# A change to a kernel

A Trainium2 kernel in Tile. Each change is traced through the code before it is run; then its result is given, and at the end why.

## The inputs

From the reference program:

~~~python
D_MODEL = 1024
BATCH = 1
SEQ = 2048
DEPTH = 1
N_META = 16
D_SSD = D_MODEL
SSD_HEAD_DIM = 64
SSD_HEADS = D_SSD // SSD_HEAD_DIM
SSD_GROUPS = 4
SSD_STATE = 128
SSD_CONV_K = 4
SSD_CHUNK = 128
SSD_CONV_DIM = D_SSD + 2 * SSD_GROUPS * SSD_STATE
GLA_HEADS = 4
GLA_DK = D_MODEL // 2
GLA_DV = D_MODEL
GLA_HEAD_K = GLA_DK // GLA_HEADS
GLA_HEAD_V = GLA_DV // GLA_HEADS
GLA_GATE_RANK = 16
GLA_GATE_TEMP = 16.0
GLA_CHUNK = 64
N_BRANCH = 2
D_BRANCH = D_MODEL
IN_WIDTHS = (
    D_SSD,
    SSD_CONV_DIM,
    SSD_HEADS,
    GLA_DK,
    GLA_DK,
    GLA_DV,
    GLA_DV,
    GLA_GATE_RANK,
    N_BRANCH * D_MODEL,
)
N_IN = sum(IN_WIDTHS)
EPS = 1e-6
kernel_name = "hybrid_ssd_gla_gated_merge"
_drawn_inputs = setup_inputs
def setup_inputs(seed: int = 0) -> dict:
    key = jax.random.key(seed)
    ks = jax.random.split(key, 16)
    f32 = jnp.float32
    nrm = jax.random.normal
    x = nrm(ks[0], (BATCH, SEQ, D_MODEL), f32)
    meta_tokens = nrm(ks[1], (N_META, D_MODEL), f32)
    norm_w = 1.0 + 0.02 * nrm(ks[2], (DEPTH, D_MODEL), f32)
    w_in = nrm(ks[3], (DEPTH, D_MODEL, N_IN), f32) * D_MODEL ** -0.5
    conv_w = nrm(ks[4], (DEPTH, SSD_CONV_K, SSD_CONV_DIM), f32) * SSD_CONV_K ** -0.5
    conv_b = 0.02 * nrm(ks[5], (DEPTH, SSD_CONV_DIM), f32)
    dt_init = jnp.exp(jax.random.uniform(ks[6], (DEPTH, SSD_HEADS), f32,
                                         minval=math.log(1e-3), maxval=math.log(1e-1)))
    dt_bias = dt_init + jnp.log(-jnp.expm1(-dt_init))
    a_log = jnp.log(jax.random.uniform(ks[7], (DEPTH, SSD_HEADS), f32, minval=1.0, maxval=16.0))
    d_skip = 1.0 + 0.1 * nrm(ks[8], (DEPTH, SSD_HEADS), f32)
    ssd_norm_w = 1.0 + 0.02 * nrm(ks[9], (DEPTH, D_SSD), f32)
    gla_gate_w2 = nrm(ks[10], (DEPTH, GLA_GATE_RANK, GLA_DK), f32) * GLA_GATE_RANK ** -0.5
    gla_gate_b = 0.5 * nrm(ks[11], (DEPTH, GLA_DK), f32)
    gla_norm_w = 1.0 + 0.02 * nrm(ks[12], (DEPTH, GLA_HEAD_V), f32)
    w_branch = nrm(ks[13], (DEPTH, N_BRANCH, D_BRANCH, D_MODEL), f32) * D_BRANCH ** -0.5
    w_out = nrm(ks[14], (DEPTH, D_MODEL, D_MODEL), f32) * D_MODEL ** -0.5
    final_norm_w = 1.0 + 0.02 * nrm(ks[15], (D_MODEL,), f32)
    return {"x": x, "meta_tokens": meta_tokens, "norm_w": norm_w, "w_in": w_in,
            "conv_w": conv_w, "conv_b": conv_b, "dt_bias": dt_bias, "a_log": a_log,
            "d_skip": d_skip, "ssd_norm_w": ssd_norm_w, "gla_gate_w2": gla_gate_w2,
            "gla_gate_b": gla_gate_b, "gla_norm_w": gla_norm_w, "w_branch": w_branch,
            "w_out": w_out, "final_norm_w": final_norm_w}
def setup_inputs(seed=0):
    import zlib
    import numpy as np
    out = dict(_drawn_inputs(seed))
    spreads = {}
    factors = {'norm_w': 3.013,
     'conv_b': 19.448,
     'ssd_norm_w': 200.0,
     'gla_norm_w': 106.192,
     'final_norm_w': 23.433,
     'd_skip': 62.073}
    for name, (base, spread) in spreads.items():
        noise = np.random.default_rng([zlib.crc32(name.encode()), seed]).standard_normal(out[name].shape)
        drawn = base * np.exp(spread * noise) if base else spread * noise
        out[name] = __import__('jax').numpy.asarray(drawn.astype(out[name].dtype))
    for name, factor in factors.items():
        out[name] = (out[name] * factor).astype(out[name].dtype)
    return out
~~~

## The kernel

This version passes the check below. Parts that the changes do not touch are left out, as marked.

~~~python
from contextlib import ExitStack, nullcontext
import concourse.bass as bass
import concourse.tile as tile
from concourse import mybir
from concourse._compat import with_exitstack
F32 = mybir.dt.float32
F32R = mybir.dt.float32r
BF16 = mybir.dt.bfloat16
U8 = mybir.dt.uint8
AF = mybir.ActivationFunctionType
ALU = mybir.AluOpType
P = 128
D = 1024
KT = 8
META = 16
BLK = 512
NCH = BLK // P
SG = 4
GH = 4
NH = 16
EPS = 1e-6
NWR = 4
NSQ = 5
NT4 = 5
NACT = 8
NC1 = 6
SPINS = (28, 3, 5)
LEVELS = (64, 32, 16, 8, 4, 2)
NMSK = len(LEVELS) + 1
QSCALE = 128.0 ** -0.5
ITEMP = 1.0 / 16.0
T_SSD = 0
T_GLA = 16
T_GATE = 32
@with_exitstack
def trunk_kernel(ctx: ExitStack, tc: tile.TileContext, xm, xmt, w_feat, w_tok, w_zm, w_br, w_o,
# ... lines 37 to 41 left out
    def mk(pool, shape, dt, tag, **kw):
        cnt[0] += 1
        return pool.tile(shape, dt, tag=tag, name=f"{tag}_{cnt[0]}", **kw)
    base = ctx.enter_context(tc.tile_pool(name="base", bufs=1))
    wdram = ctx.enter_context(tc.tile_pool(name="wdram", bufs=1, space=bass.MemoryType.DRAM))
    dpool = ctx.enter_context(tc.tile_pool(name="dpool", bufs=2, space=bass.MemoryType.DRAM))
    mhalf = base.tile([P, 4], F32, name="mhalf")
    cst = base.tile([P, 4, P], F32, name="cst")
    hgw = base.tile([P, 2], F32, name="hgw")
    end_ot = base.tile([P, NCH, 256], F32, name="end_ot")
    end_gs = [base.tile([P, BLK], F32, name=f"end_g{j}") for j in range(2)]
    nc.vector.memset(mhalf, -0.5)
    def left(name):
        return wdram.tile([P, BLK], F32, tag=name, name=name, bufs=1)
    u_left = [[left(f"u_{b}_{kt}") for kt in range(KT)] for b in range(nblk)]
    y_left = [[[left(f"y{n}_{b}_{kt}") for kt in range(KT)] for b in range(nblk)] for n in range(2)]
    HB = BLK // 2
    UNIT = 2 * BLK
# ... lines 60 to 78 left out
    def late_store(dst, src, lag=1):
        stores.setdefault(step_no[0] + lag, []).append((dst, src))
    def new_sums(name):
        return [[wdram.tile([P, 2, BLK], F32, tag=f"{name}_t{i}_{j}", name=f"{name}_t{i}_{j}", bufs=1)
                 for j in range(4)] for i in range(2)]
    def braw_u(s):
        return lambda k, t: u_left[2 * s + t][k]
    def braw_y(n, s):
        return lambda k, t: y_left[n][2 * s + t][k]
    def braw_o(k, t):
        return w_o[t, :, k * BLK:(k + 1) * BLK]
# ... lines 90 to 102 left out
    outer = ctx.enter_context(tc.tile_pool(name="outer", bufs=1))
    first = ExitStack()
    early = first.enter_context(tc.tile_pool(name="early", bufs=2))
    upools = [outer, first.enter_context(tc.tile_pool(name="upool1", bufs=1))]
    wpool = first.enter_context(tc.tile_pool(name="wpool", bufs=3))
    bpool = first.enter_context(tc.tile_pool(name="bpool", bufs=1))
    wk = first.enter_context(tc.tile_pool(name="wk", bufs=2))
    sm = first.enter_context(tc.tile_pool(name="sm", bufs=4))
    const = first.enter_context(tc.tile_pool(name="const", bufs=1))
    pj = first.enter_context(tc.tile_pool(name="pj", bufs=3, space=bass.MemoryType.PSUM))
    pt = first.enter_context(tc.tile_pool(name="pt", bufs=3, space=bass.MemoryType.PSUM))
    pc = first.enter_context(tc.tile_pool(name="pc", bufs=2, space=bass.MemoryType.PSUM))
    def bank(pool, tag):
        return mk(pool, [P, 512], F32, tag)
    ident = cst[:, 0, :]
    tri = cst[:, 1, :]
    tris = cst[:, 2:4, :]
    pv = const.tile([P, 118], F32, name="pv")
# ... lines 121 to 127 left out
    ones_r = const.tile([P, P], F32R, name="ones_r")
    ones = ones_r.bitcast(F32)
    ones_t = mk(wk, [P, P], F32, "bt")
    nc.vector.memset(ones_t, 1.0)
    nc.scalar.activation(ones_r, ones_t, AF.Copy)
    spin_bank = mk(pc, [P, 512], F32, "pc")
    def spin(n):
        for _ in range(n):
            nc.tensor.matmul(spin_bank[:, :P], ones_t, ones_t, start=True, stop=True)
    s_ssd = const.tile([P, SG, 256], F32, name="s_ssd")
    s_gla = const.tile([P, GH, 256], F32, name="s_gla")
    tails = const.tile([P, 16, 3], F32, name="tails")
# ... lines 140 to 142 left out
    def load_w(key, src, low=None):
        if key in early_w:
            return early_w.pop(key)
        n = src.shape[-1]
        raw = None if key in kept else mk(early, [P, 512], F32, "wr", bufs=NWR)[:, :n]
        hl = mk(wpool, [P, 2, 512], F32R, "whl", bufs=4)[:, :, :n]
        if raw is None:
            nc.sync.dma_start(hl.bitcast(F32), kept[key])
        else:
# ... lines 152 to 156 left out
            def low_part():
                (nc.gpsimd if low is None else nc.vector).tensor_tensor(hl[:, 1], raw, hl[:, 0].bitcast(F32),
                                                                        op=ALU.subtract)
                unsaved.append((kept[key], hl.bitcast(F32)))
            kept[key] = wdram.tile([P, 2, n], F32, tag="k_" + key, name="k_" + key, bufs=1)
# ... lines 162 to 166 left out
    def save(n):
        while len(unsaved) > n:
            nc.sync.dma_start(*unsaved.pop(0))
    def accum(ps, stat, mov, first, last, **kw):
        (sh, sl), (mh, ml) = stat, mov
        nc.tensor.matmul(ps, sh, mh, start=first, stop=False, **kw)
        nc.tensor.matmul(ps, sh, ml, start=False, stop=False, **kw)
        nc.tensor.matmul(ps, sl, mh, start=False, stop=last, **kw)
    def proj_feat(key, src, segs, moving, halves=range(2), pss=None):
        pss = pss or [bank(pj, "pj") for _ in segs]
        for half in halves:
            h, lo = load_w(f"{key}_{half}", src[:, half * 512:(half + 1) * 512])
            for k4 in range(4):
                kt = half * 4 + k4
                cs = slice(k4 * P, (k4 + 1) * P)
                for ps, (a, n) in zip(pss, segs):
                    accum(ps[:, :n], (h[:, cs], lo[:, cs]), moving(kt, a, n), kt == 0, kt == KT - 1)
        return pss
# ... lines 185 to 205 left out
    def halves_of(pool, tag):
        bks = [bank(pool, tag) for _ in range(2)]
        return bks, [(i // 2, bks[i // 2][:, i % 2 * 256:(i % 2 + 1) * 256]) for i in range(4)]
    def rstd_of(ssq, n, scale):
        r = mk(sm, [P, 4], F32, "rstd")
        nc.vector.tensor_scalar(r[:, :n], ssq, scale, EPS, op0=ALU.mult, op1=ALU.add)
        nc.gpsimd.tensor_tensor(r[:, :n], r[:, :n], mhalf[:, :n], op=ALU.pow)
        return r
    def split(h, lo, src):
        nc.scalar.activation(h, src, AF.Copy)
        nc.vector.tensor_tensor(lo, src, h.bitcast(F32), op=ALU.subtract)
    u_stores = []
    u_pools_taken = []
    def u_pair(tt):
        pair = mk(upools[len(u_pools_taken) % 2], [P, 2, KT * (META + BLK)], F32R, "u")[:, :, :KT * tt]
        u_pools_taken.append(tt)
        return [pair[:, i].rearrange("p (k t) -> p k t", k=KT) for i in range(2)]
    def scale_u(kt, xk, rbc):
        nc.vector.scalar_tensor_tensor(xk, xk, norm_w[:, kt:kt + 1], rbc, op0=ALU.mult, op1=ALU.mult)
    def to_u(b, kt, xk, uh, ul):
        m0 = 0 if b else META
        nc.scalar.activation(uh[:, kt, :m0 + BLK], xk, AF.Copy)
        if b:
            nc.scalar.dma_start(u_left[b][kt], xk[:, m0:])
        else:
            u_stores.append((u_left[b][kt], xk[:, m0:]))
        nc.vector.tensor_tensor(ul[:, kt, :m0 + BLK], xk, uh[:, kt, :m0 + BLK].bitcast(F32), op=ALU.subtract)
    def first_u():
        tt = META + BLK
        uh, ul = u_pair(tt)
        xs = []
        for kt in range(KT):
            xs.append(mk(wk, [P, META + BLK], F32, "act", bufs=NACT))
            (nc.scalar if kt % 2 else nc.sync).dma_start(xs[kt], xmt[:, kt, :tt])
        nc.sync.dma_start(cst[:, :2], cf32[:, :2])
        nc.sync.dma_start(pv, pvec)
        sq = [mk(wk, [P, 2, META + BLK], F32, "tok4", bufs=NT4) for _ in range(KT // 2)]
        total = sq[0][:, 0]
        rest = sq[-1][:, 1]
        for kt in range(KT):
            nc.scalar.activation(sq[kt // 2][:, kt % 2], xs[kt], AF.Square)
            if 0 < kt < KT - 1:
                nc.vector.tensor_tensor(total, total, sq[kt // 2][:, kt % 2], op=ALU.add)
        lows, got = [], {}
        for q in range(4):
# ... lines 251 to 254 left out
        ps = bank(pt, "pt")
# ... lines 256 to 260 left out
        spin(SPINS[1])
        r = mk(sm, [P, n], F32, "rs5", bufs=1)
        nc.vector.tensor_scalar(r, ps[:, :2 * n].rearrange("p (i two) -> p i two", two=2)[:, :, 0], 1.0 / D, EPS,
                                op0=ALU.mult, op1=ALU.add)
        nc.gpsimd.tensor_tensor(r, r, mhalf[:, 0:1].to_broadcast([P, n]), op=ALU.pow)
        for low_part in lows:
            low_part()
        rb, rm = bank(pt, "pt"), bank(pt, "pt")
        for c in range(NCH):
            nc.tensor.matmul(rb[:, c * P:(c + 1) * P], r[:, c:c + 1].to_broadcast([P, P]), ident,
                             start=True, stop=True)
        nc.tensor.matmul(rm[:, :META], r[:META, NCH:].to_broadcast([META, P]), ident[:META, :META],
                         start=True, stop=True)
        spin(SPINS[2])
        for kt in range(2):
            scale_u(kt, xs[kt][:, META:], rb)
            scale_u(kt, xs[kt][:, :META], rm[:, :META])
        rbc = mk(early, [P, 3 + META + BLK], F32, "cin")[:, :tt]
        for kt in range(KT):
            if 2 <= kt + 1 < KT:
# ... lines 281 to 286 left out
    def load_u(b):
        row0 = META + b * BLK
        uh, ul = u_pair(BLK)
        def fetch(src):
            xt = mk(early, [P, META + BLK], F32, "acc", bufs=4)[:, :BLK]
            nc.sync.dma_start(xt, src)
            return xt
        def fetch_rows(c):
            r0 = row0 + c * P
            return [fetch(xm[r0:r0 + P, i * BLK:(i + 1) * BLK]) for i in range(2)]
        def rows_rstd(xts, n):
            ss = mk(sm, [P, 1], F32, "ss")
            s2 = mk(sm, [P, 2], F32, "ss2")
            for i, xt in enumerate(xts):
                nc.scalar.activation(xt, xt, AF.Square, accum_out=s2[:, i:i + 1])
            nc.vector.tensor_tensor(ss, s2[:, 0:1], s2[:, 1:2], op=ALU.add)
            r = mk(sm, [P, 1], F32, "rs1")
            nc.vector.tensor_scalar(r[:n], ss[:n], 1.0 / D, EPS, op0=ALU.mult, op1=ALU.add)
            nc.gpsimd.tensor_tensor(r[:n], r[:n], mhalf[:n, 0:1], op=ALU.pow)
            return r
# ... lines 307 to 314 left out
        for c in range(NCH):
            nc.tensor.matmul(rb[:, c * P:(c + 1) * P], rs[c].to_broadcast([P, P]), ident, start=True, stop=True)
        rbc = mk(early, [P, 3 + META + BLK], F32, "cin")[:, :BLK]
        nc.scalar.activation(rbc, rb, AF.Copy)
        cols = [fetch(xmt[:, kt, row0:row0 + BLK]) for kt in range(2)]
# ... lines 320 to 329 left out
    def fetch_u(b):
        next_u[b] = yield from load_u(b)
    with tc.manual_schedule(engines={mybir.EngineType.Activation, mybir.EngineType.DVE,
# ... lines 333 to 335 left out
        hv = const.tile([P, 2, NH], F32, name="hv")
        nc.sync.dma_start(hv, hvec)
        hcw = const.tile([P, 16, 4], F32, name="hcw")
        nc.vector.tensor_scalar(hcw, conv_w, 0.5, None, op0=ALU.mult)
        hcb = const.tile([P, 16], F32, name="hcb")
        nc.vector.tensor_scalar(hcb, conv_b, 0.5, None, op0=ALU.mult)
        hsw = const.tile([P, 8], F32, name="hsw")
        nc.vector.tensor_scalar(hsw, ssd_w, 0.5, None, op0=ALU.mult)
        nc.vector.tensor_scalar(hgw, gla_w, 0.5, None, op0=ALU.mult)
        nega = const.tile([P, NH], F32, name="nega")
        nc.scalar.activation(nega, hv[:, 1], AF.Exp)
        nc.vector.tensor_scalar(nega, nega, -1.0, None, op0=ALU.mult)
        w2r = mk(early, [P, META + BLK], F32, "acc", bufs=4)[:48, :512]
        for i in range(3):
            nc.sync.dma_start(w2r[16 * i:16 * i + 16, :], gw2)
        w2 = const.tile([48, 512], F32R, name="w2")
        nc.scalar.activation(w2, w2r, AF.Copy)
        nc.vector.tensor_tensor(w2[32:48], w2r[32:48], w2[32:48].bitcast(F32), op=ALU.subtract)
        msk = const.tile([P, NMSK, P], U8, name="msk")
        mstg = mk(wk, [P, D], F32, "tok4", bufs=NT4)[:, :NMSK * P]
        nc.sync.dma_start(mstg, cmsk)
        nc.vector.tensor_copy(msk.rearrange("p l t -> p (l t)"), mstg)
    class Block:
        pass
    def new_block(b, u):
        o = Block()
        o.b, o.u = b, u
        o.m0 = META if b == 0 else 0
        o.tt = o.m0 + BLK
        o.segs_all = [(0, o.tt // 2), (o.tt // 2, o.tt // 2)] if b == 0 else [(0, BLK)]
        o.segs_real = [(o.m0, BLK)]
        o.starts = [o.m0 + c * P for c in range(NCH)]
        o.chunks = ([(0, META)] if o.m0 else []) + [(a, P) for a in o.starts]
        o.ci0 = 1 if o.m0 else 0
        o.nck = len(o.chunks)
        for nm in ("tkd", "tkc", "ntc", "wde", "ecu", "dec"):
            setattr(o, nm, mk(bpool, [P, 5, NH], F32, nm, bufs=1))
        o.cumd = mk(dpool, [NH, BLK], F32, "cumd")
        o.g_all = mk(bpool, [P, GH, META + BLK], F32, "g_all")
        o.both = None
        if o.m0:
            o.both = mk(early, [P, KT, 2 * META], F32R, "both", bufs=1)
            for i in range(2):
                nc.gpsimd.tensor_copy(o.both[:, :, i * META:(i + 1) * META], u[i][:, :, :META].bitcast(F32))
        o.alr = mk(bpool, [P, 5, 48], F32, "alr")
        o.mov = lambda kt, a, n: tuple(t[:, kt, a:a + n] for t in u)
        return o
    def dt_chain(o, psd):
        m0, nck, ci0 = o.m0, o.nck, o.ci0
        tkd, tkc, wde, ecu, dec = o.tkd, o.tkc, o.wde, o.ecu, o.dec
        def t80(tag):
            return mk(sm, [P, 5, NH], F32, tag, bufs=1)[:, :nck]
        x = t80("dx")
        for i in range(nck):
            nc.vector.tensor_tensor(x[:, i], psd[i][:, 256:272], hv[:, 0], op=ALU.add)
            nc.scalar.activation(
                o.alr[:, i].rearrange("p (r c) -> p r c", c=16),
                psd[i][:, 272:288].unsqueeze(1).to_broadcast([P, 3, 16]), AF.Copy)
        e = t80("de")
        nc.scalar.activation(e, x, AF.Abs)
        nc.scalar.activation(e, e, AF.Exp, scale=-1.0)
        w1 = t80("dw")
        nc.vector.tensor_scalar(w1, e, 1.0, None, op0=ALU.add)
        ln = t80("dl")
        nc.scalar.activation(ln, w1, AF.Ln)
        nc.vector.scalar_tensor_tensor(e, w1, 1.0, e, op0=ALU.subtract, op1=ALU.subtract)
        nc.vector.tensor_tensor(ln, ln, e, op=ALU.subtract)
        dt = tkd[:, :nck]
        nc.vector.scalar_tensor_tensor(dt, x, 0.0, ln, op0=ALU.max, op1=ALU.add)
        nc.vector.tensor_tensor(x, dt, nega.unsqueeze(1).to_broadcast([P, nck, NH]), op=ALU.mult)
        yield
        ps = bank(pt, "pt")
        nc.tensor.matmul(ps[:, :nck * NH], tri, x.rearrange("p c h -> p (c h)"), start=True, stop=True)
        nc.vector.tensor_copy(tkc[:, :nck].rearrange("p c h -> p (c h)"), ps[:, :nck * NH])
        nc.vector.tensor_scalar(o.ntc[:, :nck], tkc[:, :nck], -1.0, None, op0=ALU.mult)
        ps = bank(pt, "pt")
        if m0:
            nc.tensor.matmul(ps[:, :NH], ones[:META], x[:META, 0], start=True, stop=True)
        nc.tensor.matmul(ps[:, ci0 * NH:nck * NH], ones, x[:, ci0:].rearrange("p c h -> p (c h)"),
                         start=True, stop=True)
        psv = ps[:, :nck * NH].rearrange("p (c h) -> p c h", h=NH)
        nc.scalar.activation(dec[:, :nck], psv, AF.Exp)
        nc.vector.tensor_tensor(wde[:, :nck], psv, tkc[:, :nck], op=ALU.subtract)
        nc.vector.tensor_scalar(wde[:, :nck], wde[:, :nck], 0.0, None, op0=ALU.min)
        nc.scalar.activation(wde[:, :nck], wde[:, :nck], AF.Exp)
        nc.vector.tensor_tensor(wde[:, :nck], wde[:, :nck], dt, op=ALU.mult)
        nc.scalar.activation(ecu[:, :nck], tkc[:, :nck], AF.Exp)
        yield
        ps = bank(pt, "pt")
        for c in range(NCH):
            nc.tensor.transpose(ps[:NH, c * P:(c + 1) * P], tkc[:, ci0 + c], ident)
        cr = mk(early, [P, 3 + META + BLK], F32, "cin")[:NH, :BLK]
        nc.scalar.activation(cr, ps[:NH], AF.Copy)
        nc.scalar.dma_start(o.cumd, cr)
    def gates(o):
        m0, tt, chunks, g_all = o.m0, o.tt, o.chunks, o.g_all
        ast = mk(wk, [P, META + BLK], F32R, "act", bufs=NACT)[:48, :tt]
        for a, n in ([(0, META), (m0, BLK)] if m0 else [(0, BLK)]):
            ps = bank(pt, "pt")
            for i, (ca, cn) in enumerate(chunks):
                if a <= ca < a + n:
                    nc.tensor.transpose(ps[:48, ca - a:ca - a + cn], o.alr[:cn, i], ident[:cn, :cn])
            nc.scalar.activation(ast[:, a:a + n], ps[:48, :n], AF.Copy)
            nc.vector.tensor_tensor(ast[:32, a:a + n], ps[:32, :n], ast[:32, a:a + n].bitcast(F32),
                                    op=ALU.subtract)
            nc.scalar.activation(ast[:16, a:a + n], ps[:16, :n], AF.Copy)
        yield
        for h2 in range(0, GH, 2):
            gmt = mk(wk, [P, 2, META + BLK], F32, "tok4", bufs=NT4)
            for h in (h2, h2 + 1):
                gm = gmt[:, h % 2, :tt]
                gb = gate_b[:, h:h + 1]
                for i, (a, n) in enumerate(o.segs_all):
                    ps = bank(*((pt, "pt") if i else (pj, "pj")))
                    nc.tensor.matmul(ps[:, :n], w2[:, h * P:(h + 1) * P], ast[:, a:a + n],
                                     start=True, stop=True)
                    nc.vector.tensor_scalar(gm[:, a:a + n], ps[:, :n], gb, 0.0, op0=ALU.add, op1=ALU.min)
                    nc.scalar.activation(g_all[:, h, a:a + n], ps[:, :n], AF.Abs, bias=gb)
            ga = g_all[:, h2:h2 + 2, :tt]
            nc.scalar.activation(ga, ga, AF.Exp, scale=-1.0)
            nc.scalar.activation(ga, ga, AF.Ln, bias=1.0)
            yield
            for h in (h2, h2 + 1):
                nc.vector.tensor_tensor(gmt[:, h % 2, :tt], gmt[:, h % 2, :tt], g_all[:, h, :tt], op=ALU.subtract)
                for a, n in chunks:
                    nc.vector.tensor_tensor_scan(g_all[:, h, a:a + n], ones[:, :n], gmt[:, h % 2, a:a + n], 0.0,
                                                 op0=ALU.mult, op1=ALU.add)
                yield
    def ssd_proj(o, g):
        m0, tt = o.m0, o.tt
        feats = []
        zs = mk(wk, [P, NCH, 256], F32, "tok4", bufs=NT4)
        if g == 0:
            pss = [bank(*pl) for pl in [(pj, "pj")] * 3 + [(pt, "pt")] + ([(pc, "pc")] if m0 else [])]
            yield from proj_tok("zm", w_zm, o.u, o.starts + [0] * o.ci0, list(enumerate(pss)), 288, 1, 256)
            begin(dt_chain(o, pss[NCH:] + pss[:NCH]))
            done = [(ps[:, :256], zs[:, c]) for c, ps in enumerate(pss[:NCH])]
        else:
            pss, places = halves_of(pj, "pj")
            yield from proj_tok(f"z{g}", w_tok[g], o.u, o.starts, places)
            done = [(ps, zs[:, 2 * r:2 * r + 2].rearrange("p c f -> p (c f)")) for r, ps in enumerate(pss)]
        for ps, dst in done:
            nc.scalar.activation(dst, ps, AF.Tanh, scale=0.5)
            nc.vector.scalar_tensor_tensor(dst, dst, 1.0, ps, op0=ALU.add, op1=ALU.mult)
        yield
        for j in range(4):
            ti = g * 4 + j
            pss = proj_feat(f"s{ti}", w_feat[T_SSD + ti], o.segs_all, o.mov)
            cin = mk(early, [P, 3 + META + BLK], F32, "cin")
            acc = mk(early, [P, META + BLK], F32, "acc", bufs=4)[:, :tt]
            nc.scalar.activation(cin[:, 0:3], tails[:, ti, :], AF.Copy)
            for ps, (a, n) in zip(pss, o.segs_all):
                nc.scalar.activation(cin[:, 3 + a:3 + a + n], ps[:, :n], AF.Copy)
                nc.scalar.activation(acc[:, a:a + n], ps[:, :n], AF.Identity, scale=hcw[:, ti, 3:4],
                                     bias=hcb[:, ti:ti + 1])
            nc.gpsimd.tensor_copy(tails[:, ti, :], cin[:, tt:tt + 3])
            for k in range(3):
                nc.vector.scalar_tensor_tensor(acc, cin[:, k:k + tt], hcw[:, ti, k:k + 1], acc,
                                               op0=ALU.mult, op1=ALU.add)
            f = mk(wk, [P, META + BLK], F32, "act", bufs=NACT)
            nc.scalar.activation(f[:, :tt], acc, AF.Tanh)
            nc.vector.scalar_tensor_tensor(f[:, :tt], f[:, :tt], 1.0, acc, op0=ALU.add, op1=ALU.mult)
            feats.append(f)
            yield
        begin(ssd_scan(o, g, feats, zs))
    cbs = {}
    def fetch_cb(o, g, c):
        cbs[g, c] = cb = mk(early, [P, 4, P], F32, "cb", bufs=3)
        nc.scalar.dma_start(cb, o.cumd[4 * g:4 * g + 4, c * P:(c + 1) * P].unsqueeze(0).to_broadcast([P, 4, P]))
    def ssd_scan(o, g, feats, zs):
        m0, ci0 = o.m0, o.ci0
        tkd, tkc, wde, ecu, dec = o.tkd, o.tkc, o.wde, o.ecu, o.dec
        x0, x1, bf, cf = feats
        fetch_cb(o, g, 0)
        fetch_cb(o, g, 1)
        yield
        hs = slice(4 * g, 4 * g + 4)
        def hb(t, n):
            return t.unsqueeze(2).to_broadcast([n, 4, 64])
        if m0:
            ps = bank(pt, "pt")
            for j, f in enumerate((x0, x1, bf)):
                nc.tensor.transpose(ps[:META, j * P:(j + 1) * P], f[:, :META], ident)
            xw = mk(wk, [P, 4, 64], F32, "c1", bufs=NC1)
            nc.vector.tensor_tensor(xw[:META], ps[:META, :256].rearrange("p (a c) -> p a c", c=64),
                                    hb(wde[:META, 0, hs], META), op=ALU.mult)
            btm = mk(wk, [P, P], F32, "bt")
            nc.scalar.activation(btm[:META], ps[:META, 256:384], AF.Copy)
        def meta_state():
            ps = bank(pc, "pc")
            nc.tensor.matmul(ps[:, :256], btm[:META], xw[:META].rearrange("p a c -> p (a c)"),
                             start=True, stop=True)
            nc.vector.tensor_copy(s_ssd[:, g], ps[:, :256])
        sc = bank(pc, "pc")
        for c in range(NCH):
            a = m0 + c * P
            nc.tensor.matmul(sc[:, c * P:(c + 1) * P], bf[:, a:a + P], cf[:, a:a + P], start=True, stop=True)
        scm = mk(wk, [P, NCH, P], F32, "sq", bufs=NSQ)
        nc.vector.tensor_tensor(scm, sc.rearrange("p (c t) -> p c t", t=P),
                                tri.unsqueeze(1).to_broadcast([P, NCH, P]), op=ALU.mult)
        yt = mk(wk, [P, NCH, 256], F32, "tok4", bufs=NT4)
        ssq = mk(sm, [P, 4], F32, "ssq")
        held = {}
        def before(c):
# ... lines 540 to 545 left out
            for j, f in enumerate((x0, x1, bf)):
                nc.tensor.transpose(ps[:, j * P:(j + 1) * P], f[:, a:a + P], ident)
            px = ps[:, :256].rearrange("p (h c) -> p h c", c=64)
            xdt = mk(wk, [P, 4, 64], F32, "c1", bufs=NC1)
# ... lines 550 to 552 left out
            nc.vector.tensor_tensor(yt[:, c].rearrange("p (h c) -> p h c", c=64), px,
                                    hb(d_skip[:, hs], P), op=ALU.mult)
            bt = mk(wk, [P, P], F32, "bt")
            nc.scalar.activation(bt, ps[:, 256:384], AF.Copy)
            dm = mk(wk, [P, 4, P], F32, "sq", bufs=NSQ)
            for h in range(4):
                nc.vector.tensor_scalar(dm[:, h], cb[:, h], o.ntc[:, ci, 4 * g + h:4 * g + h + 1], 0.0,
                                        op0=ALU.add, op1=ALU.min)
            nc.scalar.activation(dm, dm, AF.Exp)
            nc.vector.tensor_tensor(dm, dm, scm[:, c].unsqueeze(1).to_broadcast([P, 4, P]), op=ALU.mult)
            held[c] = xdt, xw, bt, dm
        def after(c):
            a = m0 + c * P
            ci = ci0 + c
            xdt, xw, bt, dm = held.pop(c)
            py = bank(pc, "pc")
            for h in range(4):
                nc.tensor.matmul(py[:, h * 64:(h + 1) * 64], dm[:, h], xdt[:, h], start=True, stop=True)
            nc.tensor.matmul(py[:, 256:512], cf[:, a:a + P], s_ssd[:, g], start=True, stop=True)
            if c < NCH - 1 or o.b < nblk - 1:
                pst = bank(pc, "pc")
                nc.tensor.matmul(pst[:, :256], bt, xw.rearrange("p a c -> p (a c)"), start=True, stop=True)
                sv = s_ssd[:, g].rearrange("p (h c) -> p h c", c=64)
                nc.gpsimd.tensor_tensor(sv, sv, hb(dec[:, ci, hs], P), op=ALU.mult)
# ... lines 577 to 598 left out
        for c in range(NCH):
            nc.scalar.activation(yt[:, c], yt[:, c], AF.Identity, scale=r[:, c:c + 1])
        yield
        for j in range(2):
            ps = bank(pt, "pt")
            for c in range(NCH):
                nc.tensor.transpose(ps[:, c * P:(c + 1) * P], yt[:, c, j * P:(j + 1) * P], ident)
            yo = mk(wk, [P, BLK], F32, "gg", bufs=4)
            nc.scalar.activation(yo, ps, AF.Identity, scale=hsw[:, 2 * g + j:2 * g + j + 1])
            nc.scalar.dma_start(y_left[0][o.b][2 * g + j], yo)
    def gla_keys(o, h):
        t0 = T_GLA + 4 * h
        qs = mk(wk, [P, META + BLK], F32, "act", bufs=NACT)
        ps, = proj_feat(f"g{t0}", w_feat[t0], o.segs_real, o.mov)
        nc.scalar.activation(qs[:, :BLK], ps, AF.Copy, scale=QSCALE)
        yield
        kf = mk(wk, [P, META + BLK], F32, "act", bufs=NACT)
        for ps, (a, n) in zip(proj_feat(f"g{t0 + 1}", w_feat[t0 + 1], o.segs_all, o.mov), o.segs_all):
            nc.scalar.activation(kf[:, a:a + n], ps[:, :n], AF.Copy)
        return qs, kf
    def gla_values(o, h):
        m0 = o.m0
        vh = mk(wk, [P, NCH, 256], F32R, "tok4", bufs=NT4)
        vl = mk(wk, [P, NCH, 256], F32R, "tok4", bufs=NT4)
        vm = None
        pss, places = halves_of(pj, "pj")
        if m0:
            vm = mk(wk, [P, 256], F32, "c1", bufs=NC1)[:2 * META]
            pv5 = bank(pt, "pt")
            places.append((2, pv5[:, :256]))
        yield from proj_tok(f"v{h}", w_tok[SG + h], o.u, o.starts + [0] * o.ci0, places, both=o.both)
        if m0:
            nc.scalar.activation(vm, pv5[:2 * META, :256], AF.Copy)
        for r, ps in enumerate(pss):
            split(*[t[:, 2 * r:2 * r + 2].rearrange("p c f -> p (c f)") for t in (vh, vl)], ps)
        return (vh, vl), vm
    def gla_gates(o, h, gs):
        t0 = T_GLA + 4 * h
        end = o.b == nblk - 1 and h == GH - 1
        for j in range(2):
            pss = None
            for halves in ((0,), (1,)) if end and j else (range(2),):
                if pss:
                    yield
                pss = proj_feat(f"g{t0 + 2 + j}", w_feat[t0 + 2 + j], o.segs_real, o.mov, halves, pss)
            ps, = pss
            gg = end_gs[j] if end else mk(wk, [P, BLK], F32, "gg", bufs=4)
            nc.scalar.activation(gg, ps, AF.Tanh, scale=0.5)
            nc.vector.scalar_tensor_tensor(gg, gg, 1.0, ps, op0=ALU.add, op1=ALU.mult)
            gs.append(gg)
            yield
    def gla_proj(o, h):
        got = {"gs": []}
        keys = yield from gla_keys(o, h)
        last = o.b == nblk - 1
        if last and h == GH - 1:
            begin(gla_scan(o, h, *keys, got))
            yield
            got["v"] = yield from gla_values(o, h)
            yield
            yield from gla_gates(o, h - 1, held_gates.pop())
            yield from gla_gates(o, h, got["gs"])
        else:
            yield
            got["v"] = yield from gla_values(o, h)
            if last and h == GH - 2:
                begin(gla_scan(o, h, *keys, got))
                held_gates.append(got["gs"])
                yield
            else:
                yield
                yield from gla_gates(o, h, got["gs"])
                begin(gla_scan(o, h, *keys, got))
    held_gates = []
    def gla_scan(o, h, qs, kf, got):
        m0, tt = o.m0, o.tt
        gf = o.g_all[:, h, :tt]
        gr = gf[:, m0:]
        q = qs[:, :BLK]
        k = kf[:, m0:tt]
        grc = gr.rearrange("p (c t) -> p c t", t=P)
        kd = mk(wk, [P, META + BLK], F32, "act", bufs=NACT)
        gl = mk(sm, [P, NCH + 1], F32, "gl")
        nc.scalar.activation(gl[:, :NCH], grc[:, :, P - 1], AF.Copy, scale=ITEMP)
        if m0:
            nc.scalar.activation(gl[:, NCH:], gf[:, META - 1:META], AF.Copy, scale=ITEMP)
            nc.scalar.activation(kd[:, :META], gf[:, :META], AF.Exp, scale=-ITEMP, bias=gl[:, NCH:])
        for c in range(NCH):
            cs = slice(m0 + c * P, m0 + (c + 1) * P)
            nc.scalar.activation(kd[:, cs], gf[:, cs], AF.Exp, scale=-ITEMP, bias=gl[:, c:c + 1])
        nc.vector.tensor_tensor(kd[:, :tt], kd[:, :tt], kf[:, :tt], op=ALU.mult)
        egl = mk(sm, [P, NCH], F32, "egl")
        nc.scalar.activation(egl, gl[:, :NCH], AF.Exp)
        qg = mk(wk, [P, META + BLK], F32, "act", bufs=NACT)[:, :BLK]
        nc.scalar.activation(qg, gr, AF.Exp, scale=ITEMP)
        nc.vector.tensor_tensor(qg, qg, q, op=ALU.mult)
        xa = mk(wk, [P, 2, P], F32, "c1", bufs=NC1)
        kqs = {}
        def level_in(half):
            nb = BLK // (2 * half)
            npc = P // (2 * half)
            def view(t):
                return t.rearrange("p (b two h) -> p b two h", two=2, h=half)
            def view5(t):
                return t.rearrange("p (r o b two h) -> p r o b two h", o=2, b=npc, two=2, h=half)
            ex = mk(wk, [P, BLK], F32, "sq", bufs=NSQ)
            kq = mk(wk, [P, BLK], F32, "sq", bufs=NSQ)
            ev = view(ex)
            nc.vector.tensor_tensor(
                ex.rearrange("p (b s) -> p b s", s=2 * half), gr.rearrange("p (b s) -> p b s", s=2 * half),
                view(gr)[:, :, 0, half - 1:half].to_broadcast([P, nb, 2 * half]), op=ALU.subtract)
            nc.scalar.activation(ev[:, :, 0], ev[:, :, 0], AF.Exp, scale=-ITEMP)
            nc.scalar.activation(ev[:, :, 1], ev[:, :, 1], AF.Exp, scale=ITEMP)
            nc.vector.tensor_tensor(view(kq)[:, :, 0], ev[:, :, 0], view(k)[:, :, 0], op=ALU.mult)
            for i in range(2):
                nc.vector.tensor_tensor(view5(kq)[:, :, 1 - i, :, 1], view5(ex)[:, :, i, :, 1],
                                        view5(q)[:, :, i, :, 1], op=ALU.mult)
            kqs[half] = kq
        def level_out(half):
            kq = kqs.pop(half)
            ps = bank(pc, "pc")
            for r in range(2):
                nc.tensor.matmul(ps[:, r * P:(r + 1) * P], kq[:, 2 * r * P:(2 * r + 1) * P],
                                 kq[:, (2 * r + 1) * P:(2 * r + 2) * P], start=True, stop=True)
            pv2 = ps[:, :256].rearrange("p (r t) -> p r t", t=P)
            if half == 64:
                nc.scalar.activation(xa, pv2, AF.Copy)
            else:
                mi = msk[:, LEVELS.index(half)].unsqueeze(1).to_broadcast([P, 2, P])
                nc.vector.copy_predicated(xa, mi, pv2)
        level_in(64)
        yield
        if m0:
            ps = bank(pt, "pt")
            kdm = mk(wk, [P, P], F32, "bt")[:, :2 * META]
            nc.vector.tensor_copy(kdm.rearrange("p (r t) -> p r t", r=2),
                                  kd[:, :META].unsqueeze(1).to_broadcast([P, 2, META]))
            nc.tensor.transpose(ps[:2 * META, :P], kdm, ident)
            btm = mk(wk, [P, P], F32, "bt")
            nc.scalar.activation(btm[:2 * META], ps[:2 * META, :P], AF.Copy)
        ps = bank(pt, "pt")
        for c in range(NCH):
            nc.tensor.transpose(ps[:, c * P:(c + 1) * P], kd[:, m0 + c * P:m0 + (c + 1) * P], ident)
        kdt = [mk(wk, [P, NCH, P], F32R, "kdt", bufs=2) for _ in range(2)]
        split(*[t.rearrange("p c t -> p (c t)") for t in kdt], ps)
        level_in(32)
        level_out(64)
        level_in(16)
        yield
        if m0:
            ps = bank(pc, "pc")
            nc.tensor.matmul(ps[:, :256], btm[:2 * META], got["v"][1], start=True, stop=True)
            nc.vector.tensor_copy(s_gla[:, h], ps[:, :256])
        level_out(32)
        level_in(8)
        level_out(16)
        level_in(4)
        yield
        level_out(8)
        level_in(2)
        level_out(4)
        def halves(t):
            return t.rearrange("p (r o b two) -> p r o b two", o=2, b=P // 2, two=2)
        pn = mk(wk, [P, 2, P // 2, 2], F32, "c1", bufs=NC1)
        for i in range(2):
            eo = pn[:, :, :, 1 - i]
            nc.vector.tensor_tensor(eo, halves(gr)[:, :, i, :, 1], halves(gr)[:, :, i, :, 0], op=ALU.subtract)
        nc.scalar.activation(pn, pn, AF.Exp, scale=ITEMP)
        for i in range(2):
            eo = pn[:, :, :, 1 - i]
            nc.vector.tensor_tensor(eo, eo, halves(q)[:, :, i, :, 1], op=ALU.mult)
            nc.vector.tensor_tensor(eo, eo, halves(k)[:, :, i, :, 0], op=ALU.mult)
        pd = mk(wk, [P, BLK], F32, "sq", bufs=NSQ)
        nc.vector.tensor_tensor(pd, q, k, op=ALU.mult)
        parts = []
        for src, n, tg, nb in ((pn.rearrange("p r b o -> p (r b o)"), 256, "c1", NC1), (pd, BLK, "sq", NSQ)):
            hl = [mk(wk, [P, n], F32R, tg, bufs=nb) for _ in range(2)]
            split(*hl, src)
            parts.append((hl, n))
        yield
        level_out(2)
        sums_ = []
        for hl, n in parts:
            ps = bank(pt, "pt")
            for i in range(2):
                nc.tensor.matmul(ps[:, :n], ones_r, hl[i], start=i == 0, stop=i == 1)
            sums_.append(ps)
        nc.vector.copy_predicated(xa, msk[:, len(LEVELS)].unsqueeze(1).to_broadcast([P, 2, P]),
                                  sums_[0][:, :256].rearrange("p (r t) -> p r t", t=P))
        att = mk(wk, [P, NCH, P], F32, "sq", bufs=NSQ)
        nc.vector.tensor_tensor(att.rearrange("p (r o) t -> p r o t", o=2),
                                xa.unsqueeze(2).to_broadcast([P, 2, 2, P]),
                                tris.unsqueeze(1).to_broadcast([P, 2, 2, P]), op=ALU.mult)
        nc.vector.copy_predicated(att, msk[:, 0].unsqueeze(1).to_broadcast([P, NCH, P]),
                                  sums_[1].rearrange("p (c t) -> p c t", t=P))
        atp = [mk(wk, [P, NCH, P], F32R, "atp", bufs=2) for _ in range(2)]
        split(*[t[:, 0::2] for t in atp], att[:, 0::2])
        yield
        ps = bank(pt, "pt")
        for r in range(2):
            nc.tensor.transpose(ps[:, r * P:(r + 1) * P], att[:, 2 * r + 1], ident)
        split(*[t[:, 1::2] for t in atp], ps[:, :256].rearrange("p (c t) -> p c t", t=P))
        yield
        very_last = o.b == nblk - 1 and h == GH - 1
        ot = end_ot if very_last else mk(wk, [P, NCH, 256], F32, "ot", bufs=1)
        ssq = mk(sm, [P, 4], F32, "ssq")
        def urgent():
            return tc.high_priority() if very_last else nullcontext()
        for c in range(NCH):
            more = c < NCH - 1 or o.b < nblk - 1
            po = bank(pc, "pc")
            vc = [t[:, c] for t in got["v"][0]]
            if more:
                accum(po[:, 256:], [t[:, c] for t in kdt], vc, True, True)
            accum(po[:, :256], [t[:, c] for t in atp], vc, True, False)
            nc.tensor.matmul(po[:, :256], qg[:, c * P:(c + 1) * P], s_gla[:, h], start=False, stop=True)
            with urgent():
                if more:
                    nc.vector.scalar_tensor_tensor(s_gla[:, h], s_gla[:, h], egl[:, c:c + 1], po[:, 256:],
                                                   op0=ALU.mult, op1=ALU.add)
                nc.scalar.activation(ot[:, c], po[:, :256], AF.Copy)
                jk = mk(wk, [P, 256], BF16, "junk", bufs=1)
                nc.scalar.activation(jk, po[:, :256], AF.Square, accum_out=ssq[:, c:c + 1])
            if c % 2:
                yield
        with urgent():
            r = rstd_of(ssq, 4, 1.0 / 256)
            for c in range(NCH):
                nc.scalar.activation(ot[:, c], ot[:, c], AF.Identity, scale=r[:, c:c + 1])
        if very_last:
            return
# ... lines 830 to 834 left out
    def gla_turn(ot, gs, pool, tag):
        for j in range(2):
            ps = bank(pool, tag)
            for c in range(NCH):
                nc.tensor.transpose(ps[:, c * P:(c + 1) * P], ot[:, c, j * P:(j + 1) * P], ident)
            nc.vector.scalar_tensor_tensor(gs[j], ps, hgw[:, j:j + 1], gs[j], op0=ALU.mult, op1=ALU.mult)
    running, begun = [], []
    def begin(gen):
        begun.append(gen)
    def step():
        running.extend(begun)
        begun.clear()
        for gen in list(running):
            if next(gen, running) is running:
                running.remove(gen)
    def beside_unit(key):
        for j in range(4):
            for c in range(2):
                yield from make_sums(early, "wr", NWR, *sums[key], j, c, nc.sync)
    def w_gate(n, i, j):
        return w_feat[T_GATE + 2 * n + i, :, j * BLK:(j + 1) * BLK].rearrange("p (k c) -> p k c", c=P)
    area, ring = [], {"ar": (0, 8), "as": (8, 6), "br": (14, 2)}
    turn = dict.fromkeys(ring, 0)
    def part(tag):
        at0, n = ring[tag]
        i = at0 + turn[tag] % n
        turn[tag] += 1
        return area[0][:, i * BLK:(i + 1) * BLK]
    def raw_a(src):
        t = part("ar").rearrange("p (k c) -> p k c", c=P)
        nc.sync.dma_start(t, src)
        return t
    def sums_a(eng, a11, a12, a21, a22):
        s1, s2, s4 = [part("as").rearrange("p (k c) -> p k c", c=P) for _ in range(3)]
        eng.tensor_tensor(s1, a21, a22, op=ALU.add)
        eng.tensor_tensor(s2, s1, a11, op=ALU.subtract)
        eng.tensor_tensor(a21, a11, a21, op=ALU.subtract)
        eng.tensor_tensor(s4, a12, s2, op=ALU.subtract)
        return {1: a11, 2: a12, 3: s4, 4: a22, 5: s1, 6: s2, 7: a21}
    first_a = {}
    def begin_a():
        area.append(mk(outer, [P, 2, KT * (META + BLK)], F32, "u").rearrange("p i x -> p (i x)"))
        raws = {}
        for n in range(2):
            raws[n] = [raw_a(w_gate(n, i, j)) for i in range(2) for j in range(2)]
            yield
        for n in range(2):
            yield
            first_a[n] = sums_a(nc.gpsimd, *raws[n])
# ... lines 884 to 903 left out
    def pool2(name, bufs, **kw):
        return second.enter_context(tc.tile_pool(name=name, bufs=bufs, reuse_waits="tile", **kw))
# ... lines 906 to 912 left out
    def raw_b():
        taken[0] += 1
        return part("br") if taken[0] % 7 > 4 else mk(npl, [P, BLK], F32, "br")
# ... lines 916 to 919 left out
    m_left = [[wdram.tile([P, 4, BLK], F32, tag=f"m_{b}_{j}", name=f"m_{b}_{j}", bufs=1) for j in range(2)]
              for b in range(nblk)]
    USES = {2: (0, 0), 5: (1, 1), 4: (1, 0), 3: (0, 1)}
    store = late_store
    added = {}
    def store_due(i):
        for k in sorted(k for k in stores if k <= i):
            for dst, src in stores.pop(k):
                nc.gpsimd.dma_start(dst, src)
        for k in sorted(k for k in added if k <= i):
            for dst, src in added.pop(k):
                nc.gpsimd.dma_start(dst, src, accum_op=ALU.add)
    class Stage:
        def __init__(self, name, key, npairs, araw, use, fetch=None, ahead=0, before=None):
            self.name, self.npairs, self.araw, self.use = name, npairs, araw, use
            self.fetch, self.ahead, self.before = fetch, ahead, before
            self.braw, self.sums = sums[key]
            self.b, self.braws, self.a, self.ps, self.snap = {}, {}, {}, {}, {}
        def load_b(self, p, j):
            src = {1: lambda j: self.braw(j, 0), 2: lambda j: self.braw(4 + j, 0), 3: lambda j: self.braw(4 + j, 1),
                   4: lambda j: self.sums[1][j][:, 1], 5: lambda j: self.sums[0][j][:, 1],
                   6: lambda j: self.sums[1][j][:, 0], 7: lambda j: self.sums[0][j][:, 0]}[p]
            raw = self.braws[p, j] = raw_b()
            nc.sync.dma_start(raw, src(j))
        def prep_b(self, p, j):
            raw = self.braws[p, j]
            t = mk(bp1 if p == 1 else bpl, [P, 2, BLK], F32R, f"b{p}")
            nc.scalar.activation(t[:, 0], raw, AF.Copy)
            nc.vector.tensor_tensor(t[:, 1], raw, t[:, 0].bitcast(F32), op=ALU.subtract)
            self.b[p, j] = t
        def load_a(self, n):
            def raw(i, j):
                return raw_a(self.araw(n, i, j))
            if n not in self.a:
                self.a[n] = raw(0, 0), raw(0, 1), raw(1, 0)
                return
            (a11, a12, a21), a22 = self.a[n], raw(1, 1)
            self.a[n] = sums_a(nc.vector, a11, a12, a21, a22)
        def prep_a(self, n, p):
            src = self.a[n][p]
            t = mk(apl, [P, 2, 4, P], F32R, "a")
            nc.scalar.activation(t[:, 0], src, AF.Copy)
            nc.vector.tensor_tensor(t[:, 1], src, t[:, 0].bitcast(F32), op=ALU.subtract)
            self.a[n][p] = t
        def product(self, n, p):
# ... lines 965 to 970 left out
            for j in range(4):
                bt = self.b[p, j]
                accum(ps, (a[:, 0, j], a[:, 1, j]), (bt[:, 0], bt[:, 1]), p in (1, 2, 7) and j == 0, j == 3,
                      skip_group_check=True)
            if p in (1, 6, 5):
# ... lines 976 to 981 left out
    def io():
        return mk(opl, [P, BLK], F32, "io", bufs=8)
    def total(ps, snap):
        if snap is None:
            return ps
        nc.vector.tensor_tensor(snap, snap, ps, op=ALU.add)
        return snap
    def gate_stage(s):
        def use(n, i, t, ps, snap):
            x = total(ps, snap)
            th = io() if snap is None else snap
            nc.scalar.activation(th, x, AF.Tanh, scale=0.5)
            store(g_left[2 * s + t][2 * n + i], th)
        return Stage(f"gate{s}", ("g", s), 8,
                     w_gate, use)
    def branch_stage(s, nb):
        got = {}
        def fetch(n, i, t):
            d, b = 2 * n + i, 2 * s + t
            got[n, i, t] = io()
            nc.sync.dma_start(got[n, i, t], g_left[b][nb * 8 + d])
        def use(n, i, t, ps, snap):
            d, b = 2 * n + i, 2 * s + t
            th = got.pop((n, i, t))
            x = total(ps, snap)
            nc.vector.scalar_tensor_tensor(th, th, 1.0, x, op0=ALU.add, op1=ALU.mult)
            if nb == 0:
                store(m_left[b][d // 4][:, d % 4], th)
            else:
                added.setdefault(step_no[0] + 2, []).append((m_left[b][d // 4][:, d % 4], th))
# ... lines 1012 to 1014 left out
    def out_stage():
        fns, res, ssq, last = [], {}, {}, []
        rows = seq // P
        def fetch(n, i, t):
            r0 = (2 * n + i) * P
            res[n, i, t] = r = io()
            nc.sync.dma_start(r, xm[META + r0:META + r0 + P, t * BLK:(t + 1) * BLK])
        def before(n, i, t, snap):
            r = res[n, i, t]
            if snap is not None:
                nc.vector.scalar_tensor_tensor(r, snap, 0.5, r, op0=ALU.mult, op1=ALU.add)
        def use(n, i, t, ps, snap):
            row = 2 * n + i
            with tc.high_priority() if row == rows - 1 else nullcontext():
                finish(row, n, i, t, ps)
        def finish(row, n, i, t, ps):
# ... lines 1031 to 1036 left out
            jk = area[0][:, 16 * BLK:].bitcast(BF16)
            nc.scalar.activation(jk, r, AF.Square, scale=D ** -0.5, accum_out=q[:, t:t + 1])
            while last:
                last.pop()()
# ... lines 1041 to 1045 left out
            while len(fns) < 2:
                fns.append(mk(npl, [P, BLK], F32, "br"))
                nc.sync.dma_start(fns[-1], fnw[:, (len(fns) - 1) * BLK:len(fns) * BLK].to_broadcast([P, BLK]))
            nc.vector.tensor_scalar(q[:, 0:1], q[:, 0:1], q[:, 1:2], EPS, op0=ALU.add, op1=ALU.add)
            nc.gpsimd.tensor_tensor(q[:, 0:1], q[:, 0:1], mhalf[:, 0:1], op=ALU.pow)
            def scale_act(o, dst):
                nc.scalar.activation(o, o, AF.Identity, scale=q[:, 0:1])
                nc.scalar.dma_start(dst, o)
            for hf in (t, 1 - t):
# ... lines 1055 to 1077 left out
    PS = (1, 2, 6, 7, 5, 3, 4)
# ... lines 1079 to 1083 left out
    AHEAD, LOAD = 5, 7.5
    todo = {}
    def at(pos, fn):
        pos = max(pos, -1)
        todo.setdefault(int(pos // 1), []).append((pos, len(todo), fn))
# ... lines 1089 to 1117 left out
    def run(i):
        for _, _, fn in sorted(todo.get(i, []), key=lambda e: e[0]):
            fn()
# ... lines 1121 to 1132 left out
def _layout(inputs):
# ... lines 1134 to 1138 left out
    def tiles(w, width):
        n = w.shape[1] // width
        t = w.reshape(KT, P, n, width).transpose(2, 1, 0, 3)
        return np.ascontiguousarray(t.reshape(n, P, KT * width))
    o_z, o_xs, o_b, o_c, o_dt = 0, 1024, 2048, 2560, 3072
    o_q, o_k, o_v, o_g, o_a, o_m = 3088, 3600, 4112, 5136, 6160, 6176
    def cols(o, n):
        return w_in[:, o:o + n]
# ... lines 1147 to 1170 left out
    def pcol(v):
        return v.reshape(-1, P).T
# ... lines 1173 to 1178 left out
    cb_t = cb.reshape(16, P)[order].T
    d_skip = np.broadcast_to(np.asarray(inputs["d_skip"])[0][None], (P, NH))
    pvec = np.concatenate([pcol(np.asarray(inputs["norm_w"])[0]), cw_t, cb_t,
                           pcol(np.asarray(inputs["ssd_norm_w"])[0]), pcol(np.asarray(inputs["gla_norm_w"])[0]),
                           pcol(np.asarray(inputs["gla_gate_b"])[0]), d_skip], axis=1)
    hvec = np.stack([np.asarray(inputs["dt_bias"])[0], np.asarray(inputs["a_log"])[0]])
    hvec = np.broadcast_to(hvec[None], (P, 2, NH))
    xmt = np.ascontiguousarray(xm.T.reshape(KT, P, -1).transpose(1, 0, 2))
    return {"xm": xm, "xmt": xmt, "w_feat": w_feat, "w_tok": w_tok, "w_zm": w_zm, "w_br": w_br, "w_o": w_o, "cf32": cf32, "cmsk": cmsk.reshape(P, -1),
            "pvec": pvec, "fnw": np.asarray(inputs["final_norm_w"])[None], "hvec": hvec,
            "gw2": np.asarray(inputs["gla_gate_w2"])[0]}
def kernel(**inputs):
# ... lines 1191 to 1195 left out
    for name, a in _layout(inputs).items():
        a = _np.ascontiguousarray(a)
        arrays[f"in_{name}"] = a
        args.append(nc.dram_tensor(f"in_{name}", a.shape, mybir.dt.from_np(a.dtype), kind="ExternalInput").ap())
    shape = inputs["x"].shape
    args.append(nc.dram_tensor("out_h", shape[1:], F32, kind="ExternalOutput").ap())
# ... lines 1202 to 1206 left out
~~~

## The check

Each version is built for the chip and then run in the instruction-level simulator with its race detector on. The run must end, and the outputs must be finite and agree with the reference within bounds. A version can fail by a data race, a semaphore race, a deadlock, NaN or inf, wrong values, a read of memory that it has not written, or a refusal by the build. The simulator fills memory that was never written with NaN and refuses most reads of bytes that still belong to an earlier tile. Tile gives a tile its slot at its first write; tiles of one tag take their slots in the order in which the code first writes them, while other ready work may be reordered; a deadlock over slots is found when the kernel is built.

## Change 1, to the kernel above

~~~diff
--- before.py
+++ after.py
@@ -424,7 +424,7 @@
         ps = bank(pt, "pt")
         for c in range(NCH):
             nc.tensor.transpose(ps[:NH, c * P:(c + 1) * P], tkc[:, ci0 + c], ident)
-        cr = mk(early, [P, 3 + META + BLK], F32, "cin")[:NH, :BLK]
+        cr = mk(wk, [P, BLK], F32, "sq", bufs=NSQ)[:NH]
         nc.scalar.activation(cr, ps[:NH], AF.Copy)
         nc.scalar.dma_start(o.cumd, cr)
     def gates(o):
@@ -682,11 +682,14 @@
         nc.scalar.activation(gl[:, :NCH], grc[:, :, P - 1], AF.Copy, scale=ITEMP)
         if m0:
             nc.scalar.activation(gl[:, NCH:], gf[:, META - 1:META], AF.Copy, scale=ITEMP)
-            nc.scalar.activation(kd[:, :META], gf[:, :META], AF.Exp, scale=-ITEMP, bias=gl[:, NCH:])
+            kdm = mk(sm, [P, 2, META], F32, "kdm", bufs=1)
+            nc.scalar.activation(kdm, gf[:, :META].unsqueeze(1).to_broadcast([P, 2, META]), AF.Exp,
+                                 scale=-ITEMP, bias=gl[:, NCH:])
+            nc.vector.tensor_tensor(kdm, kdm, kf[:, :META].unsqueeze(1).to_broadcast([P, 2, META]), op=ALU.mult)
         for c in range(NCH):
             cs = slice(m0 + c * P, m0 + (c + 1) * P)
             nc.scalar.activation(kd[:, cs], gf[:, cs], AF.Exp, scale=-ITEMP, bias=gl[:, c:c + 1])
-        nc.vector.tensor_tensor(kd[:, :tt], kd[:, :tt], kf[:, :tt], op=ALU.mult)
+        nc.vector.tensor_tensor(kd[:, m0:tt], kd[:, m0:tt], k, op=ALU.mult)
         egl = mk(sm, [P, NCH], F32, "egl")
         nc.scalar.activation(egl, gl[:, :NCH], AF.Exp)
         qg = mk(wk, [P, META + BLK], F32, "act", bufs=NACT)[:, :BLK]
@@ -730,10 +733,7 @@
         yield
         if m0:
             ps = bank(pt, "pt")
-            kdm = mk(wk, [P, P], F32, "bt")[:, :2 * META]
-            nc.vector.tensor_copy(kdm.rearrange("p (r t) -> p r t", r=2),
-                                  kd[:, :META].unsqueeze(1).to_broadcast([P, 2, META]))
-            nc.tensor.transpose(ps[:2 * META, :P], kdm, ident)
+            nc.tensor.transpose(ps[:2 * META, :P], kdm.rearrange("p r t -> p (r t)"), ident)
             btm = mk(wk, [P, P], F32, "bt")
             nc.scalar.activation(btm[:2 * META], ps[:2 * META, :P], AF.Copy)
         ps = bank(pt, "pt")
~~~

### Trace

1. Hunks in order.
   - dt_chain: `cr` moves from early tag "cin" (2 slots, 2124 B) to wk tag "sq" (NSQ = 5, 2048 B), sliced `[:NH]`, shape [16, 512].
   - gla_scan head: under `if m0`, a new sm tile `kdm` [128, 2, 16] F32 (bufs=1). ACT writes it from `gf[:, :META]` broadcast, and DVE multiplies it by `kf[:, :META]` broadcast. The write of `kd[:, :META]` goes.
   - The `kd` multiply narrows from `:tt` to `m0:tt`, with `k` as second operand.
   - Second segment of gla_scan: the "bt" tile `kdm` and its `tensor_copy` go; the PE transpose reads the new `kdm` flattened to [128, 32].

2. Shape and order of `cr`. `mk(wk, [P, BLK], F32, "sq", bufs=NSQ)[:NH]` is [16, 512]. `nc.scalar.activation(cr, ps[:NH], AF.Copy)` reads [16, 512] from one bank, filled by four transposes at columns 0, 128, 256 and 384. Then `nc.scalar.dma_start(o.cumd, cr)` goes to `[NH, BLK]`, so every byte the DMA reads is written by the ACT copy. Both sit on the ACT queue, but the DMA's read is ordered by Tile's tracked dependency rather than by the queue. The layout is unchanged, so `fetch_cb` reads the same values.

3. Can `cr` starve on "sq"? It needs one slot and is released by its own DMA, which waits on the ACT copy. The question is whether five tiles can be live at that code point with their last readers written later.
   - gla_scan after its first segment: `kq64` remains, 1 live.
   - After the second: `level_in(32)` makes ex and kq, `level_out(64)` ends kq64, `level_in(16)` makes two more. Left are kq32 and kq16, 2 live.
   - After the third: kq8 and kq4, 2 live. 
   - After the fourth: kq2 and the two split parts of `pd`, 3 live. `pd` itself ends at `split`.
   - After the fifth: `att`, 1 live. Then none.
   So a suspended gla_scan holds at most 3, leaving 2 for a one-slot request.

4. An ssd_scan beside it holds `scm` plus any `dm` in `held`. For the same block, `begin(ssd_scan(...))` for g = 0 comes after four projected tiles with a `yield` after each, while dt_chain has three segments and was begun before them. Only a scan left over from the previous block could overlap. The driver's ordering and part of ssd_scan are left out, so that overlap cannot be counted fully. What is printed shows a gla_scan resuming needs two fresh slots at each level, a heavier demand than `cr`. No printed combination reaches five held tiles at `cr`, so a cycle is possible only through unseen order.

5. Does the moved `cr` disturb "cin"? It removes one user; `cin` in ssd_proj and `rbc` in first_u and load_u keep the 2 slots. Fewer requests on that tag add no wait.

6. New ACT operation. Output `kdm` is [128, 2, 16]; the input is `gf[:, :META].unsqueeze(1).to_broadcast([P, 2, META])`, step 0 over 2, also [128, 2, 16]. Bias `gl[:, NCH:]` is column 4 of a 5-column tile, [128, 1]. It is written just above by `nc.scalar.activation(gl[:, NCH:], gf[:, META - 1:META], AF.Copy, scale=ITEMP)`. The Trainium skill (ScalarE) gives func(scale * in + bias), with a per-partition pointer bias allowed. The result is exp(-g/16 + g_last/16), as before, in both copies.

7. New DVE operation. `kdm` in place times `kf[:, :META]` broadcast: both inputs start at partition 0 in SBUF, so the two-quadrant hazard does not arise. In-place overlap is exact (same addresses) and there are two tensor inputs, so the 2-port split does not apply. `kf` is written over `segs_all` = (0, 264), (264, 264) in block 0, which covers columns 0 to 15. ACT write to DVE read-modify-write to PE read are tracked dependencies on one tile.

8. Does anything still read `kd[:, :META]`, which now stays NaN? The reads of `kd` are the multiply `kd[:, m0:tt]` and the transposes `kd[:, m0 + c * P:m0 + (c + 1) * P]`. For block 0, c = 0 reads 16..143 and c = 3 reads 400..527. The exp loop writes the same slices. The only former reader of columns 0..15 was the removed `tensor_copy`. For later blocks m0 = 0 and the multiply covers 0..511. `k = kf[:, m0:tt]` is defined above the use and matches in width (512). No unwritten read exists here.

9. The transpose: `kdm.rearrange("p r t -> p (r t)")` is contiguous [128, 32], output `ps[:32, :128]`, fp32 in and out with `ident`. Row r*16 + t holds meta token t, the same as the old copy. `btm[:2 * META]` then meets `got["v"][1]`, 32 rows, unchanged.

10. One slot for `kdm`: is head h+1's first write reached in code before head h's transpose? In block 0 (nblk is 4 for 2048 tokens), `begin(gla_scan(...))` ends gla_proj(h). The next begin follows the yields of gla_keys, gla_values and gla_gates of h+1, while head h's transpose is in its second segment. The release therefore precedes the request, and the next write waits on a PE read that needs nothing later. "bt" loses a tile per head; its remaining `btm` still precedes its matmul.

11. Space. "sq" and "cin" keep their sizes; sm grows by 2*16*4 = 128 B. The printed first-phase pools: base 10264, outer 33792, early 28056, upool1 33792, wpool 16384, bpool 11328, wk 76416, const 12856, sm about 1700. That is about 224588 B before padding and unseen tiles. It exceeds 208 KiB (212992 B) but lies 4788 B under 224 KiB (229376 B).

12. Step 11's total contradicts 208 KiB as this build's limit, since the version before already held it. Against 224 KiB, 128 B fits even with about 1 KiB of padding for the small sm tiles. Lines 140 to 142 are left out, so the exact remainder stays open, though the growth is tiny.

13. Weighing: arithmetic is identical, all reads are written, and operands are legal. The riskiest new access is `cr` on "sq", closed by its immediate DMA release and by suspended scans leaving a slot; the residue is the unseen driver order. Next is the uninitialised `kd[:, :META]`, closed by `kd[:, m0:tt]`. The forecast is a pass.

Verdict before the run: it passes the check (chance of passing: 87 in 100).

### Result

The version passed the check.

## Why change 1 passed

A near version was refused by the build:

~~~text
AssertionError: matmul: the stationary operand (lhsT) lowers to [[528, 128], [0, 2], [1, 16]], which must be a [K, M] pattern with exactly one free dimension (got 3 dims including the partition dim); slice or rearrange lhsT so its free dims merge (the compiler back end: "RHS AP can only have one free dimension")
  line 1200, in kernel: trunk_kernel(tc, *args)
  line 895, in trunk_kernel: step()
  line 845, in step: if next(gen, running) is running:
  line 733, in gla_scan: nc.tensor.transpose(ps[:2 * META, :P], kd[:, :META].unsqueeze(1).to_broadcast([P, 2, META]), ident)
~~~

From that version to this one:

~~~diff
--- before.py
+++ after.py
@@ -683,9 +683,12 @@
         if m0:
             nc.scalar.activation(gl[:, NCH:], gf[:, META - 1:META], AF.Copy, scale=ITEMP)
-            nc.scalar.activation(kd[:, :META], gf[:, :META], AF.Exp, scale=-ITEMP, bias=gl[:, NCH:])
+            kdm = mk(sm, [P, 2, META], F32, "kdm", bufs=1)
+            nc.scalar.activation(kdm, gf[:, :META].unsqueeze(1).to_broadcast([P, 2, META]), AF.Exp,
+                                 scale=-ITEMP, bias=gl[:, NCH:])
+            nc.vector.tensor_tensor(kdm, kdm, kf[:, :META].unsqueeze(1).to_broadcast([P, 2, META]), op=ALU.mult)
         for c in range(NCH):
             cs = slice(m0 + c * P, m0 + (c + 1) * P)
             nc.scalar.activation(kd[:, cs], gf[:, cs], AF.Exp, scale=-ITEMP, bias=gl[:, c:c + 1])
-        nc.vector.tensor_tensor(kd[:, :tt], kd[:, :tt], kf[:, :tt], op=ALU.mult)
+        nc.vector.tensor_tensor(kd[:, m0:tt], kd[:, m0:tt], k, op=ALU.mult)
         egl = mk(sm, [P, NCH], F32, "egl")
         nc.scalar.activation(egl, gl[:, :NCH], AF.Exp)
@@ -731,5 +734,5 @@
         if m0:
             ps = bank(pt, "pt")
-            nc.tensor.transpose(ps[:2 * META, :P], kd[:, :META].unsqueeze(1).to_broadcast([P, 2, META]), ident)
+            nc.tensor.transpose(ps[:2 * META, :P], kdm.rearrange("p r t -> p (r t)"), ident)
             btm = mk(wk, [P, P], F32, "bt")
             nc.scalar.activation(btm[:2 * META], ps[:2 * META, :P], AF.Copy)
~~~

The change removes the "bt" copy of the 16 meta columns but still gives the PE transpose 32 columns, each meta column twice. The place most likely to break is that operand. In the near version it was `kd[:, :META].unsqueeze(1).to_broadcast([P, 2, META])`. The message shows its lowering: `[[528, 128], [0, 2], [1, 16]]`. The step 0 over 2 and the step 1 over 16 cannot merge, and the stationary operand must have "exactly one free dimension". That rule comes from the message.

Here ACT writes both copies into a real tile, `kdm = mk(sm, [P, 2, META], F32, "kdm", bufs=1)`, and DVE multiplies both. The broadcasts are now inputs of ACT and DVE only. The transpose reads `kdm.rearrange("p r t -> p (r t)")`, whose steps 16 and 1 merge into one run of 32. In the kernel before the change, the copy into the "bt" tile `kdm` gave the same protection.

Dropping the write of `kd[:, :META]` is safe: the multiply now covers `m0:tt`, and the remaining transposes begin at `m0`.

On a chip. No chip run of this version is shown, and a pass in the simulator leaves that open.

The trace in hindsight. Step 9 decided it, by noting that the flattened `kdm` is contiguous, [128, 32]. It did not name the one-free-dimension rule for a stationary operand, and step 13 ranked `cr` as the riskiest access.

Step 8 is false in "which now stays NaN": the eight `xs` tiles fill all eight "act" slots, 528 columns each, so columns 0 to 15 of `kd` hold an earlier tile's bytes. It is also false in calling the removed `tensor_copy` the only former reader of those columns: the old multiply over `kd[:, :tt]` read them too, and the change narrows it to `m0:tt`. Its conclusion that nothing reads them now holds.

The totals in step 11 recount correctly. Step 4 rested on an unseen driver and left-out scan lines, and step 12 on left-out lines and on the earlier version having fitted. The pass settles both doubts for the build: the slots of "sq" and the space suffice.

To carry over. When a change removes a staging copy that fed a PE transpose, check that the new stationary operand's free dimensions merge into one; a repeat made by a step-0 broadcast over a 16-column slice does not, while a tile holding both copies does.
